# A change to a kernel

A Trainium2 kernel in raw Bass for eight cores. Each change is traced through the code before it is run; then its result is given, and at the end why.

## The inputs

From the reference program:

~~~python
D_MODEL = 2048
BATCH = 4
SEQ = 2048
DEPTH = 1
DEC_BATCH = 128
DEC_SEQ = 1
N_META = 16
D_SSD = D_MODEL
SSD_HEADDIM = 64
SSD_HEADS = D_SSD // SSD_HEADDIM
SSD_GROUPS = 4
SSD_STATE = 128
SSD_CONV = 4
D_SC = D_MODEL
SC_CONV = 3
CHUNK = 128
EPS = 1e-5
D_GN = SSD_GROUPS * SSD_STATE
D_XBC = D_SSD + 2 * D_GN
D_MIX = D_SSD + D_SC
SPLITS = (D_SSD, D_SSD + D_XBC, D_SSD + D_XBC + SSD_HEADS,
          D_SSD + D_XBC + SSD_HEADS + D_SC, D_SSD + D_XBC + SSD_HEADS + 2 * D_SC,
          D_SSD + D_XBC + SSD_HEADS + 3 * D_SC)
D_IN_PROJ = D_SSD + D_XBC + SSD_HEADS + 4 * D_SC
def setup_inputs(seed: int = 0) -> dict:
    key = jax.random.key(seed)
    ks = jax.random.split(key, 20)
    f32 = jnp.float32
    x_prompt = jax.random.normal(ks[0], (BATCH, SEQ, D_MODEL), f32)
    x_sample = jax.random.normal(ks[1], (DEC_BATCH, DEC_SEQ, D_MODEL), f32)
    state_ssm = 0.1 * jax.random.normal(ks[2], (DEPTH, DEC_BATCH, SSD_HEADS, SSD_HEADDIM, SSD_STATE), f32)
    state_ssd_conv = jax.random.normal(ks[3], (DEPTH, DEC_BATCH, SSD_CONV - 1, D_XBC), f32)
    state_short_conv = jax.random.normal(ks[4], (DEPTH, DEC_BATCH, SC_CONV - 1, D_SC), f32)
    meta_tokens = jax.random.normal(ks[5], (N_META, D_MODEL), f32)
    norm_w = 1.0 + 0.02 * jax.random.normal(ks[6], (DEPTH, D_MODEL), f32)
    w_in = jax.random.normal(ks[7], (DEPTH, D_MODEL, D_IN_PROJ), f32) * D_MODEL ** -0.5
    conv_ssd_w = jax.random.normal(ks[8], (DEPTH, SSD_CONV, D_XBC), f32) * SSD_CONV ** -0.5
    conv_ssd_b = 0.02 * jax.random.normal(ks[9], (DEPTH, D_XBC), f32)
    dt0 = jnp.exp(jax.random.uniform(ks[10], (DEPTH, SSD_HEADS), f32) * (math.log(0.1) - math.log(0.001)) + math.log(0.001))
    dt_bias = dt0 + jnp.log(-jnp.expm1(-dt0))
    a_log = jnp.log(jax.random.uniform(ks[11], (DEPTH, SSD_HEADS), f32, 1.0, 16.0))
    d_skip = 1.0 + 0.1 * jax.random.normal(ks[12], (DEPTH, SSD_HEADS), f32)
    ssd_norm_w = 1.0 + 0.02 * jax.random.normal(ks[13], (DEPTH, D_SSD), f32)
    conv_sc_w = jax.random.normal(ks[14], (DEPTH, SC_CONV, D_SC), f32) * SC_CONV ** -0.5
    sc_norm_w = 1.0 + 0.02 * jax.random.normal(ks[15], (DEPTH, D_SC), f32)
    w_out = jax.random.normal(ks[16], (DEPTH, D_MIX, D_MODEL), f32) * D_MIX ** -0.5
    final_norm_w = 1.0 + 0.02 * jax.random.normal(ks[17], (D_MODEL,), f32)
    return {"x_prompt": x_prompt, "x_sample": x_sample, "state_ssm": state_ssm,
            "state_ssd_conv": state_ssd_conv, "state_short_conv": state_short_conv,
            "meta_tokens": meta_tokens, "norm_w": norm_w, "w_in": w_in, "conv_ssd_w": conv_ssd_w,
            "conv_ssd_b": conv_ssd_b, "dt_bias": dt_bias, "a_log": a_log, "d_skip": d_skip,
            "ssd_norm_w": ssd_norm_w, "conv_sc_w": conv_sc_w, "sc_norm_w": sc_norm_w,
            "w_out": w_out, "final_norm_w": final_norm_w}
~~~

## The kernel

This version passes the check below. Parts that the changes do not touch are left out, as marked.

~~~python
import numpy as np
from contextlib import ExitStack
import concourse.bass as bass
import concourse.mybir as mybir
from concourse.bass_utils import run_bass_kernel_spmd
F32 = mybir.dt.float32
BF16 = mybir.dt.bfloat16
AF = mybir.ActivationFunctionType
ALU = mybir.AluOpType
AX = mybir.AxisListType
D = 2048
NE = 1056
HALO0, OWN0 = 16, 32
# ... lines 14 to 17 left out
HALVES = [(32, 544), (544, 1056)]
# ... lines 19 to 23 left out
        self.value, self.after = 0, {}
# ... lines 25 to 27 left out
        self.after[key] = self.value
# ... lines 29 to 32 left out
        self.after[key] = self.value
        return self.handle, 16
    def at(self, *key):
        return self.handle, (self.known[self.name][key] if self.known else 1)
# ... lines 37 to 52 left out
        for (c0, c1) in spans:
# ... lines 54 to 60 left out
def build(known=None):
# ... lines 62 to 88 left out
    JOBS, BLOCKS, OF_JOB, BANK_BEFORE, SLOT, SLOT_BEFORE = jobs_and_blocks()
    JP, JX, JZ, JS = 0, 20, 44, 60
# ... lines 91 to 93 left out
    with ExitStack() as es:
        E = es.enter_context
        def sig(name):
            s = Sig(E(nc.semaphore(name)), name, known)
            sigs[name] = s
            return s
        def sb(name, shape, dt):
            return E(nc.sbuf_tensor("s_" + name, shape, dt))
# ... lines 102 to 107 left out
        d_scr, d_copy, d_fin = sig("d_scr"), sig("d_copy"), sig("d_fin")
        d_rows = [sig("d_rows%d" % b) for b in range(2)]
        d_wout = [sig("d_wout%d" % b) for b in range(2)]
        d_res = [sig("d_res%d" % b) for b in range(9)]
        d_y = sig("d_y")
        bar = sig("bar")
# ... lines 114 to 119 stand in the diff
        pe_buf, act_buf, dve_buf = sig("pe_buf"), sig("act_buf"), sig("dve_buf")
        pe_rows, act_rows = sig("pe_rows"), sig("act_rows")
        pe_ssd, act_ssd, dve_ssd, pool_ssd = sig("pe_ssd"), sig("act_ssd"), sig("dve_ssd"), sig("pool_ssd")
        pe_smp, act_smp, dve_smp = sig("pe_smp"), sig("act_smp"), sig("dve_smp")
        pe_sum, act_sq = sig("pe_sum"), sig("act_sq")
# ... lines 125 to 136 left out
        post_t = sb("post", [128, 24, NE], BF16)
        post = [post_t[:, ct, :] for ct in range(24)]
# ... lines 139 to 142 left out
        gi = sb("gi", [128, 16896], BF16)
        gbc = gi[:, 0:4096].bitcast(F32)
        hnb = [gi[:, 12288 + 2048 * b:14336 + 2048 * b] for b in range(2)]
# ... lines 146 to 156 stand in the diff
        Sb = sb("Sb", [128, 2048], BF16)
        hnTP = post_t[:, 8:24, :]
        St = [post_t[:, 16 + 4 * k:20 + 4 * k, :].rearrange("p a b -> p (a b)").bitcast(F32)[:, 0:2048]
              .rearrange("p (j n) -> p j n", j=16) for k in range(2)]
        cm = sb("cm", [128, 512], F32)
# ... lines 162 to 171 stand in the diff
        dtb_bc, alog_bc = hvec[:, 0:32], hvec[:, 32:64]
        a_bc = sb("a_bc", [128, 32], F32)
        wdt = sb("wdt", [128, 16, 32], BF16)
        dtP = sb("dtP", [128, 8, 32], F32)
        dtaP = sb("dtaP", [128, 8, 32], F32)
        dtO, dtaO = dtP, dtaP
# ... lines 178 to 185 stand in the diff
        svraw = sb("svraw", [128, 16, 16, 3], F32)
        svacc = sb("svacc", [128, 48], F32)
        tsb = sb("tsb", [128, 16, 16], F32)
        xlastP = sb("xlastP", [128, 24, 3], F32)
# ... lines 190 to 196 stand in the diff
        rs16 = sb("rs16", [128, 2, 16], F32)
        smp_f = sb("smp_f", [128, 2048], F32)
        xin = [gi[:, 4096 + 4096 * b:8192 + 4096 * b].bitcast(F32) for b in range(2)] + [Sf, smp_f]
        BtokP = smp_f[:].bitcast(BF16).rearrange("p (c n) -> p c n", c=8)
        xddP = [post[4 + b][:, 0:1024] for b in range(2)]
        sxp = smp_f[:, 0:384].rearrange("p (a b) -> p a b", a=24)
        decx, dtx, xdts, ysT = [smp_f[:, 384 + 256 * i:640 + 256 * i].rearrange("p (a b) -> p a b", a=16) for i in range(4)]
        yg_s = smp_f[:, 1408:1920].rearrange("p (q a b) -> p q a b", q=2, a=16)
        sacc = smp_f[:, 1920:2048].rearrange("p (a b) -> p a b", a=2)
        ps = E(nc.psum_tensor("ps", [128, 4096], F32))
# ... lines 207 to 215 left out
        def bank(i):
# ... lines 217 to 226 stand in the diff
            return cvec[:, 96 + ct:97 + ct]
# ... lines 228 to 299 left out
        def dt_pe(e, batch):
            src, tok0 = (hnTP, 0) if batch == "P" else (hnT, OWN0)
# ... lines 302 to 312 left out
        def dt_dve_sum(e, batch):
            e.wait_ge(*pe_dt.at(batch))
            e.wait_ge(*dve_init.at("a"))
            for n, (R, dt, dta, sums) in enumerate(dt_places(batch)):
                w = sums.shape[1]
                e.tensor_tensor(out=dt[0:R], in0=sums, in1=dtb_bc[0:R, :].unsqueeze(1).to_broadcast([R, w, 32]), op=ALU.add).then_inc(*dve_dt("sum", batch, n))
        def dt_act(e, batch):
            places = dt_places(batch)
            for n, (R, dt, dta, sums) in enumerate(places):
                e.wait_ge(*dve_dt.at("sum", batch, n))
                e.activation(out=dt[0:R], in_=dt[0:R], func=AF.Exp).then_inc(*act_dt("exp", batch, n))
            for n, (R, dt, dta, sums) in enumerate(places):
                e.wait_ge(*act_dt.at("exp", batch, n))
                e.activation(out=dt[0:R], in_=dt[0:R], func=AF.Ln, bias=1.0).then_inc(*act_dt("ln", batch, n))
        def dt_dve(e, batch):
            for n, (R, dt, dta, sums) in enumerate(dt_places(batch)):
                w = sums.shape[1]
                e.wait_ge(*act_dt.at("ln", batch, n))
                if batch == "P":
# ... lines 332 to 344 stand in the diff
                e.wait_ge(*pe_mm.at(OF_JOB[SLOT_BEFORE[j]][-1]))
            e.dma_start(out=Wp[:, 2048 * s:2048 * (s + 1)], in_=w_cols[col_tile(col)]).then_inc(*d_w[s].dma(j))
        def proj_steps_pe(e, n):
            j, kind, c0, c1, bk = BLOCKS[n]
            s, src = SLOT[j], (hnTP if kind == "P" else hnT)
# ... lines 350 to 378 left out
        def conv_evict_act(e, j, n):
            _, kind, c0, c1, bk = BLOCKS[n]
            rb, ct = j % 2, JOBS[j][1]
# ... lines 382 to 387 left out
        def conv_tap_act(e, j):
            ct, rb = JOBS[j][1], j % 2
# ... lines 390 to 460 left out
        def btok_act(e, j):
            e.wait_ge(*pe_pre.at("turned", j))
            e.copy(out=BtokP[:, :, 128 * j:128 * (j + 1)], in_=turned).then_inc(*act_pre("btok", j))
# ... lines 464 to 481 left out
        def first_act(e, j):
            ct = JOBS[j][1]
            e.wait_ge(*pe_pre.at("state", j))
            e.copy(out=Sf[:, 128 * ct:128 * (ct + 1)], in_=bank(5)[:, 0:128]).then_inc(*act_pre("first", j))
            if j == JX - 1:
                e.wait_ge(*act_pre.at("first", j))
                e.copy(out=Sb[:], in_=Sf[:]).then_inc(*act_pre("sb"))
        BUFS = [("x", scv[:, i, 1536 * h:1536 * (h + 1)], 12, i, h) for i in range(3) for h in range(2)]
        BUFS += [("v", ssc[:, i, :], 16, i, 0) for i in range(2)]
        def buffers_sp(e, r):
            kind, src, n, i, h = BUFS[r]
# ... lines 493 to 496 left out
            e.dma_start(out=xin[r % 2][0:16, 0:128 * n], in_=src).then_inc(*d_xin[r % 2].dma("buf", r))
# ... lines 498 to 500 left out
        def buffers_pe(e, r):
            kind, src, n, i, h = BUFS[r]
            pv = bank(7)[:, 0:16 * n].rearrange("p (j t) -> p j t", j=n)
            e.wait_ge(*d_xin[r % 2].at("buf", r))
            if r >= 1:
                e.wait_ge(*act_buf.at(r - 1))
            else:
                e.wait_ge(*dve_dt.at("sum", "O", 2))
            for j in range(n):
                ins = e.transpose(out=pv[:, j, :], in_=xin[r % 2][0:16, 128 * j:128 * (j + 1)], identity=identf[0:16, 0:16])
            ins.then_inc(*pe_buf(r))
        def buffers_act(e, r):
            kind, src, n, i, h = BUFS[r]
            pv = bank(7)[:, 0:16 * n].rearrange("p (j t) -> p j t", j=n)
            e.wait_ge(*pe_buf.at(r))
            if kind == "x":
                e.copy(out=sraw[:, 12 * h:12 * (h + 1), :, i], in_=pv).then_inc(*act_buf(r))
            else:
# ... lines 519 to 661 stand in the diff
            if i < 7:
                e.wait_ge(*dve_ssd.at("add", i, 3))
                e.copy(out=Sb[:], in_=Sf[:]).then_inc(*act_ssd("sb", i))
            yield
        def ssd_mt_dve(e, i, g):
            c0 = chunk(i)[0]
            ab = g % 2
# ... lines 669 to 729 stand in the diff
            for q in range(4):
                if q >= 2:
                    e.wait_ge(*act_ssd.at("fin", q - 2))
                for j in range(4 * q, 4 * q + 4):
                    ins = e.transpose(out=bank(5 + q % 2)[:, 128 * (j % 4):128 * (j % 4 + 1)], in_=Sf[:, 128 * j:128 * (j + 1)], identity=identf)
                ins.then_inc(*pe_ssd("fin", q))
        def fin_act(e):
            for q in range(4):
                e.wait_ge(*pe_ssd.at("fin", q))
                e.copy(out=stgf[:, 512 * q:512 * (q + 1)], in_=bank(5 + q % 2)).then_inc(*act_ssd("fin", q))
# ... lines 740 to 779 stand in the diff
            k = b % 2
# ... lines 781 to 786 left out
            e.dma_start(out=Bc[k], in_=scr[b:b + 1, :].to_broadcast([128, 1024])).then_inc(*d_bc[k].dma(b))
        def bctok_sp(e):
            e.wait_ge(*act_smp.at("bc", 1))
            e.dma_start(out=scr, in_=bctok[0:16, :]).then_inc(*d_scr.dma())
            e.wait_ge(*d_scr.at())
        def smp_sp(e):
            e.wait_ge(*dve_ssd.at("add", 7, 3))
# ... lines 794 to 822 left out
        def z_copy_act(e, n):
            j, kind, c0, c1, bk = BLOCKS[n]
# ... lines 825 to 838 left out
        def zn_act(e, k):
            if 0 <= k < 32:
                half, i = k // 16, k % 16
                c0, c1 = HALVES[half]
# ... lines 843 to 849 left out
        def zn_pe(e, k):
            if 0 <= k < 32:
                half, i = k // 16, k % 16
# ... lines 853 to 856 left out
        def zn_dve(e, k):
            if k in (15, 31):
                half = k // 16
                c0, c1 = 512 * half, 512 * (half + 1)
                e.wait_ge(*pe_zn.at(k))
                e.tensor_scalar(out=rstz[:, c0:c1], in0=bank(7), scalar1=1.0 / D, scalar2=EPS, op0=ALU.mult, op1=ALU.add).then_inc(*dve_zn("mean", half))
# ... lines 863 to 865 left out
            elif 38 <= k < 54:
                i = k - 38
                e.wait_ge(*dve_zn.at("rstd"))
                e.scalar_tensor_tensor(out=post[i][:, OWN0:NE], in0=post[i][:, OWN0:NE], scalar=cvec[:, 120 + i:121 + i],
                                       in1=rstz, op0=ALU.mult, op1=ALU.mult).then_inc(*dve_zn("tile", i))
        def sc_square_act(e, f):
            for half, (c0, c1) in enumerate(HALVES):
# ... lines 873 to 885 stand in the diff
                e.activation(out=acc[1][:, c0:c1], in_=acc[1][:, c0:c1], func=AF.Sqrt).then_inc(*act_norm("root", half))
        def sc_norm_dve(e):
            e.wait_ge(*dve_gate.at("sc", OF_JOB[JS + 63][2]))
            for half, (c0, c1) in enumerate(HALVES):
                e.wait_ge(*pe_sum.at(15, half))
                e.tensor_scalar(out=acc[1][:, c0:c1], in0=bank(5 + half), scalar1=1.0 / D, scalar2=EPS, op0=ALU.mult, op1=ALU.add).then_inc(*dve_norm("mean", half))
            for half, (c0, c1) in enumerate(HALVES):
                e.wait_ge(*act_norm.at("root", half))
                e.reciprocal(out=acc[1][:, c0:c1], in_=acc[1][:, c0:c1]).then_inc(*dve_norm("rstd", half))
        def sc_norm_tile_dve(e, f):
            if f == 0:
                e.wait_ge(*dve_norm.at("rstd", 1))
            e.scalar_tensor_tensor(out=ysc[f][:, OWN0:NE], in0=ysc[f][:, OWN0:NE], scalar=cvec[:, 184 + f:185 + f],
                                   in1=acc[1][:, OWN0:NE], op0=ALU.mult, op1=ALU.mult).then_inc(*dve_norm("tile", f))
        def c_act(e, j, n):
            _, kind, c0, c1, bk = BLOCKS[n]
# ... lines 902 to 909 left out
        def h_dve(e, j, n):
            _, kind, c0, c1, bk = BLOCKS[n]
# ... lines 912 to 1113 left out
            e.tensor_tensor(out=oa, in0=oa, in1=bank(n % 6)[0:R, 0:width], op=ALU.add).then_inc(*dve_out("sum", p, ti))
# ... lines 1115 to 1147 left out
        def tensor_program(e):
# ... lines 1149 to 1160 left out
            for j in range(2, JZ):
# ... lines 1162 to 1165 left out
                if j <= JX + 1:
                    turn_pe(e, j - 2)
                if 7 <= j <= JX + 2:
                    state_pe(e, j - 3)
                if 2 <= j <= 18 and j % 2 == 0:
# ... lines 1171 to 1181 stand in the diff
                        next(gate, None)
            fin_pe(e)
            for j in range(JS, JS + 64):
                for b, n in enumerate(OF_JOB[j]):
# ... lines 1186 to 1195 left out
        def scalar_program(e):
            e.wait_ge(*d_cm.at())
            e.copy(out=identb[:], in_=identf).then_inc(*act_init("consts"))
            for t in range(8):
                hn_act(e, t)
                if t:
                    hn_act_out(e, t - 1)
# ... lines 1203 to 1212 stand in the diff
                        dt_act(e, "P")
                    conv_evict_act(e, j, OF_JOB[j][1])
# ... lines 1215 to 1217 left out
                conv_tap_act(e, j)
                if j == 3:
# ... lines 1220 to 1246 stand in the diff
                    z_silu_act(e, 2 * i + 1)
# ... lines 1248 to 1276 left out
        def vector_program(e):
# ... lines 1278 to 1289 left out
            for j in range(JP, JZ):
# ... lines 1291 to 1296 left out
                if j == 26:
# ... lines 1298 to 1303 stand in the diff
            sconv_dve(e)
# ... lines 1305 to 1401 left out
    triL = np.triu(np.ones((128, 128), np.float32))
    triU = np.tril(np.ones((128, 128), np.float32), -1)
# ... lines 1404 to 1438 left out
        b, half = c // 2, c % 2
# ... lines 1440 to 1465 left out
        b, half = c // 2, c % 2
# ... lines 1467 to 1478 left out
~~~

## The check

Each version is built for the chip and then run in the instruction-level simulator with its race detector on. The run must end, and the outputs must be finite and agree with the reference within bounds. A version can fail by a data race, a semaphore race, a deadlock, NaN or inf, wrong values, a read of memory that it has not written, or a refusal by the build. The simulator fills memory that was never written with NaN and refuses most reads of bytes that still belong to an earlier tile.

## Change 1, to the kernel above

~~~diff
--- before.py
+++ after.py
@@ -114,6 +114,7 @@
         act_init, dve_init = sig("act_init"), sig("dve_init")
         act_hn, dve_hn, pe_tr = sig("act_hn"), sig("dve_hn"), sig("pe_tr")
         act_dt, dve_dt, pe_dt = sig("act_dt"), sig("dve_dt"), sig("pe_dt")
+        pe_sums, act_sums, dve_sums = sig("pe_sums"), sig("act_sums"), sig("dve_sums")
         pe_mm, act_ev, dve_ev = sig("pe_mm"), sig("act_ev"), sig("dve_ev")
         act_conv, dve_conv = sig("act_conv"), sig("dve_conv")
         pe_pre, act_pre, dve_pre = sig("pe_pre"), sig("act_pre"), sig("dve_pre")
@@ -146,11 +147,12 @@
         decT = [gi[:, 4160 + 1024 * b:5184 + 1024 * b].rearrange("p (r l) -> p r l", r=8) for b in range(2)]
         MT = [gi[:, 6208 + 1024 * b:7232 + 1024 * b].rearrange("p (r l) -> p r l", r=8) for b in range(2)]
         CTe = [gi[:, 512 * b:512 * (b + 1)].rearrange("p (r l) -> p r l", r=4) for b in range(4)]
-        CBm = gi[:, 9216:9728].rearrange("p (g l) -> p g l", g=4)
-        xdt = gi[:, 9728:11776]
-        xdd = gi[:, 11776:13824]
-        Btok = gi[:, 13824:14336]
-        zraw = [gi[:, 14336:16448].bitcast(F32), gi[:, 2048:4160].bitcast(F32)]
+        Eb = [gi[:, 8256 + 512 * b:8768 + 512 * b].rearrange("p (r l) -> p r l", r=4) for b in range(2)]
+        CBm = gi[:, 9280:9792].rearrange("p (g l) -> p g l", g=4)
+        xdt = gi[:, 9792:11840]
+        xdd = gi[:, 11840:13888]
+        Btok = gi[:, 13888:14400]
+        zraw = [gi[:, 14400:16512].bitcast(F32), gi[:, 2048:4160].bitcast(F32)]
         ysc_t = gi[:, 0:16896].rearrange("p (f t) -> p f t", f=16)
         ysc = [ysc_t[:, f, :] for f in range(16)]
         Sf = sb("Sf", [128, 2048], F32)
@@ -162,10 +164,9 @@
         identf, triL, triU, onesf = cm[:, 0:128], cm[:, 128:256], cm[:, 256:384], cm[:, 384:512]
         identb = sb("identb", [128, 128], BF16)
         onesb = sb("onesb", [128, 128], BF16)
-        triLb = sb("triLb", [128, 128], BF16)
-        dth_all = sb("dth_all", [128, 8, 2, 32], BF16)
-        penb = sb("penb", [128, 128], BF16)
-        negacs = sb("negacs", [128, 32], F32)
+        negacs = sb("negacs", [128, 8, 32], F32)
+        halo_f = sb("halo_f", [128, 2, 32], F32)
+        sel3 = sb("sel3", [96, 32], BF16)
         sq16 = sb("sq16", [128, 2, 16, 16], F32)
         cvec = sb("cvec", [128, 216], F32)
         hvec = sb("hvec", [128, 128], F32)
@@ -178,8 +179,6 @@
         dtH = sb("dtH", [16, 2, 32], F32)
         dtS = sb("dtS", [16, 2, 32], F32)
         sm = sb("sm", [128, 8, 32], F32)
-        eacs = sb("eacs", [128, 32], BF16)
-        eacsT = sb("eacsT", [32, 128], BF16)
         ss = sb("ss", [128, 8], F32)
         sxraw = sb("sxraw", [128, 24, 16], F32)
         sraw = gi[:, 12288:15360].bitcast(F32).rearrange("p (a b c) -> p a b c", a=24, b=16)
@@ -190,7 +189,10 @@
         xlastE = sb("xlastE", [128, 24, 3], F32)
         vlast = sb("vlast", [128, 16, 2], F32)
         szs = sb("szs", [128, 16, 16], F32)
-        sqb = [sb("sqb%d" % b, [128, 512], BF16) for b in range(2)]
+        sq_b = sb("sq_b", [128, 1024], BF16)
+        sqb = [sq_b[:, 512 * b:512 * (b + 1)] for b in range(2)]
+        acsT3 = sq_b[0:96, :].rearrange("p (c l) -> p c l", c=8)
+        cd_all = tsb[:].rearrange("p a b -> p (a b)").rearrange("p (c h) -> p c h", c=8)
         dAT = sb("dAT", [32, 2, 16], F32)
         ysn = sb("ysn", [128, 32, 16], BF16)
         junk = sb("junk", [128, 128], F32)
@@ -217,10 +219,8 @@
             return ps[:, 512 * i:512 * (i + 1)]
         def bank_bf(i):
             return ps[:, 512 * i:512 * (i + 1)].bitcast(BF16)
-        b1bf = bank_bf(1)
         xtok_ps = ps[:, 1024:2048].bitcast(BF16).rearrange("p (c t) -> p c t", c=16)
-        btok_ps = bank_bf(0)[:, 0:512].rearrange("p (g t) -> p g t", g=4)
-        sm_ps = bank(1)[:, 128:224]
+        btok_ps = bank_bf(1)[:, 0:512].rearrange("p (g t) -> p g t", g=4)
         def cw(i, ct):
             return cvec[:, 24 * i + ct:24 * i + ct + 1]
         def cb_(ct):
@@ -332,13 +332,51 @@
                     e.tensor_scalar(out=dt[0:R], in0=dt[0:R], scalar1=hvec[:, 64:65], scalar2=None, op0=ALU.mult).then_inc(*dve_dt("mask"))
                     e.wait_ge(*dve_dt.at("mask"))
                 e.tensor_tensor(out=dta[0:R], in0=dt[0:R], in1=a_bc[0:R, :].unsqueeze(1).to_broadcast([R, w, 32]), op=ALU.mult).then_inc(*dve_dt("dta", batch, n))
-            if batch == "O":
-                e.wait_ge(*dve_dt.at("dta", "O", 0))
-                e.tensor_copy(out=dth_all[:, :, 0, :], in_=dtaO[:]).then_inc(*dve_dt("high"))
-                e.wait_ge(*dve_dt.at("high"))
-                e.tensor_copy(out=sm[:], in_=dth_all[:, :, 0, :]).then_inc(*dve_dt("high32"))
-                e.wait_ge(*dve_dt.at("high32"))
-                e.tensor_tensor(out=dth_all[:, :, 1, :], in0=dtaO[:], in1=sm[:], op=ALU.subtract).then_inc(*dve_dt("low"))
+        acs3 = gi[:, 0:768].rearrange("p (c r) -> p c r", c=8)
+        acr = gi[:, 1024:1536].bitcast(F32).rearrange("p (c h) -> p c h", c=8)
+        sums7 = bank(7)[:, 0:256].rearrange("p (c h) -> p c h", c=8)
+        def sums_pe(e, part):
+            flat = dtaO[:].rearrange("p c h -> p (c h)")
+            if part == 0:
+                e.wait_ge(*dve_dt.at("dta", "O", 2))
+                e.matmul(bank(7)[:, 0:256], lhsT=triU, rhs=flat, start=True, stop=True)
+                e.matmul(bank(7)[:, 256:512], lhsT=onesf, rhs=flat, start=True, stop=True).then_inc(*pe_sums(part))
+            elif part == 1:
+                e.wait_ge(*act_sums.at("total"))
+                e.matmul(bank(7)[:, 0:256], lhsT=triL, rhs=flat, start=True, stop=True)
+                e.matmul(bank(7)[0:16, 256:288], lhsT=triU[0:16, 0:16], rhs=dtH[:, 1, :], start=True, stop=True)
+                e.matmul(bank(7)[:, 288:320], lhsT=onesf[0:16, :], rhs=dtH[:, 1, :], start=True, stop=True).then_inc(*pe_sums(part))
+            else:
+                e.wait_ge(*dve_sums.at("low"))
+                e.wait_ge(*act_sums.at("htotal"))
+                for c in range(8):
+                    ins = e.transpose(out=bank_bf(7)[0:96, 128 * c:128 * (c + 1)], in_=acs3[:, c, :], identity=identb[:])
+                ins.then_inc(*pe_sums(part))
+        def sums_act(e, part):
+            e.wait_ge(*pe_sums.at(part))
+            if part == 0:
+                e.activation(out=sm[:], in_=sums7, func=AF.Exp).then_inc(*act_sums("end"))
+                e.activation(out=cd_all, in_=bank(7)[:, 256:512].rearrange("p (c h) -> p c h", c=8), func=AF.Exp).then_inc(*act_sums("total"))
+            elif part == 1:
+                e.activation(out=negacs[:], in_=sums7, func=AF.Copy, scale=-1.0).then_inc(*act_sums("negacs"))
+                e.activation(out=halo_f[0:16, 0, :], in_=bank(7)[0:16, 256:288], func=AF.Exp).then_inc(*act_sums("hend"))
+                e.activation(out=halo_f[:, 1, :], in_=bank(7)[:, 288:320], func=AF.Exp).then_inc(*act_sums("htotal"))
+            else:
+                e.copy(out=acsT3, in_=bank_bf(7)[0:96, :].rearrange("p (c l) -> p c l", c=8)).then_inc(*act_sums("acsT3"))
+        def sums_dve(e, part):
+            if part == 0:
+                e.wait_ge(*act_sums.at("end"))
+                e.tensor_tensor(out=sm[:], in0=sm[:], in1=dtO[:], op=ALU.mult).then_inc(*dve_sums("w2"))
+            else:
+                e.wait_ge(*act_sums.at("htotal"))
+                e.tensor_tensor(out=halo_f[0:16, 0, :], in0=halo_f[0:16, 0, :], in1=dtH[:, 0, :], op=ALU.mult).then_inc(*dve_sums("hw2"))
+                e.tensor_scalar(out=acr, in0=negacs[:], scalar1=-1.0, scalar2=None, op0=ALU.mult).then_inc(*dve_sums("acs"))
+                for k, name in enumerate(("high", "mid", "low")):
+                    e.wait_ge(*dve_sums.at("acs" if k == 0 else "rest%d" % k))
+                    e.tensor_copy(out=acs3[:, :, 32 * k:32 * k + 32], in_=acr).then_inc(*dve_sums(name))
+                    if k < 2:
+                        e.wait_ge(*dve_sums.at(name))
+                        e.tensor_tensor(out=acr, in0=acr, in1=acs3[:, :, 32 * k:32 * k + 32], op=ALU.subtract).then_inc(*dve_sums("rest%d" % (k + 1)))
         def w_pool(e, j):
             s, col = SLOT[j], JOBS[j][2]
             if SLOT_BEFORE[j] is not None:
@@ -519,143 +557,111 @@
                 e.copy(out=svraw[:, :, :, i], in_=pv).then_inc(*act_buf(r))
         def chunk(i):
             if i < 0:
-                return HALO0, 16, dtH[:, 0, :], dtH[:, 1, :]
-            return OWN0 + 128 * i, 128, dtO[:, i, :], dtaO[:, i, :]
-        def quarter(g, hh):
-            qq = 2 * g + hh
-            return qq % 4, (0 if qq % 2 == 0 else 2), (1 if qq % 2 == 0 else 3)
+                return HALO0, 16, dtH[:, 0, :], halo_f[0:16, 0, :], halo_f[:, 1, :]
+            return OWN0 + 128 * i, 128, dtO[:, i, :], sm[:, i, :], cd_all[:, i, :]
+        STATE_BANK = (0, 1, 4, 5)
         def ssd_seg_pe(e, i, g):
-            dth = dth_all[:, i, :, :]
-            for r in range(8):
-                h = 8 * g + r
-                outp = bank(4 + r // 4)[:, 128 * (r % 4):128 * (r % 4 + 1)]
-                if r % 4 == 0:
-                    if g == 0 and i >= 0:
-                        e.wait_ge(*dve_ssd.at("add", i - 1, 3))
-                    if g >= 1:
-                        e.wait_ge(*act_ssd.at("dec", i, g - 1, r // 4))
-                for hl in range(2):
-                    e.matmul(outp, lhsT=dth[:, hl, h:h + 1].to_broadcast([128, 128]), rhs=triLb[:], start=(hl == 0), stop=False)
-                ins = e.matmul(outp, lhsT=identb[:], rhs=penb[:], start=False, stop=True)
-                if r % 4 == 3:
-                    ins.then_inc(*pe_ssd("seg", i, g, r // 4))
-        def ssd_cte_pe(e, i, g):
-            for hh in range(2):
-                cbi, eb, yb = quarter(g, hh)
-                if (g, hh) == (0, 0):
-                    e.wait_ge(*act_ssd.at("btok", i))
-                if (g, hh) == (0, 1):
-                    e.wait_ge(*dve_ssd.at("xdt", i))
-                if g >= 1:
-                    e.wait_ge(*dve_ssd.at("cte", i, g - 1, hh))
-                for r4 in range(4):
-                    h = 8 * g + 4 * hh + r4
-                    ins = e.matmul(bank(eb)[:, 128 * r4:128 * (r4 + 1)], lhsT=identb[0:32, h:h + 1].to_broadcast([32, 128]),
-                                   rhs=eacsT[:], start=True, stop=True)
-                ins.then_inc(*pe_ssd("e", i, g, hh))
+            for half in range(2):
+                if g == 0 and i == 0:
+                    e.wait_ge(*act_sums.at("acsT3"))
+                if g == 0:
+                    e.wait_ge(*dve_ssd.at("add", i - 1, 2 + half))
+                else:
+                    e.wait_ge(*act_ssd.at("dec", i, g - 1, half))
+                for r in range(4):
+                    h = 8 * g + 4 * half + r
+                    ins = e.matmul(bank(4 + half)[:, 128 * r:128 * (r + 1)], lhsT=sel3[:, h:h + 1].to_broadcast([96, 128]),
+                                   rhs=acsT3[:, i, :], start=True, stop=True)
+                ins.then_inc(*pe_ssd("seg", i, g, half))
         def ssd_y_pe(e, i, g):
             ab = g % 2
             e.wait_ge(*dve_ssd.at("mt", i, g))
             for hh in range(2):
-                cbi, eb, yb = quarter(g, hh)
+                q = 2 * g + hh
                 e.wait_ge(*dve_ssd.at("cte", i, g, hh))
                 if g >= 1:
                     e.wait_ge(*dve_ssd.at("y", i, g - 1, hh))
+                elif hh == 0:
+                    e.wait_ge(*dve_ssd.at("cbm", i))
+                else:
+                    e.wait_ge(*act_ssd.at("btok", i))
                 for t2 in range(2):
                     tt = 2 * hh + t2
-                    yps = bank(yb)[:, 128 * t2:128 * (t2 + 1)]
+                    yps = bank(hh)[:, 128 * t2:128 * (t2 + 1)]
                     for hp in range(2):
                         r = 2 * tt + hp
                         h = 8 * g + r
                         e.matmul(yps[64 * hp:64 * hp + 64, :], lhsT=xdt[:, 64 * h:64 * h + 64], rhs=MT[ab][:, r, :], start=True, stop=False)
-                        ins = e.matmul(yps[64 * hp:64 * hp + 64, :], lhsT=Sb[:, 64 * h:64 * h + 64], rhs=CTe[cbi][:, r - 4 * hh, :], start=False, stop=True)
+                        ins = e.matmul(yps[64 * hp:64 * hp + 64, :], lhsT=Sb[:, 64 * h:64 * h + 64], rhs=CTe[q % 4][:, r - 4 * hh, :], start=False, stop=True)
                 ins.then_inc(*pe_ssd("y", i, g, hh))
+        def ssd_xtok_pe(e, i):
+            c0, L = chunk(i)[0:2]
+            if i >= 0:
+                e.wait_ge(*dve_ssd.at("xdd" if i == 0 else "xdt", i - 1))
+            for ct in range(16):
+                ins = e.transpose(out=xtok_ps[0:L, ct, :], in_=post[ct][:, c0:c0 + L], identity=identb[:])
+            ins.then_inc(*pe_ssd("xtok", i))
         def ssd_pe(e, i):
-            c0, L, dt_ap, dta_ap = chunk(i)
+            c0, L = chunk(i)[0:2]
             with_y = i >= 0
-            if i >= 0:
-                e.wait_ge(*dve_ssd.at("add", i - 1, 3))
-                e.wait_ge(*act_ssd.at("btok", i - 1))
-            e.matmul(sm_ps[0:L, 0:32], lhsT=triU[0:L, 0:L], rhs=dta_ap, start=True, stop=True)
-            ins = e.matmul(sm_ps[:, 32:64], lhsT=onesf[0:L, :], rhs=dta_ap, start=True, stop=True)
-            if with_y:
-                ins = e.matmul(sm_ps[0:L, 64:96], lhsT=triL[0:L, 0:L], rhs=dta_ap, start=True, stop=True)
-            ins.then_inc(*pe_ssd("sums", i))
-            if with_y:
+            if i < 0:
+                ssd_xtok_pe(e, i)
+            else:
+                e.wait_ge(*dve_ssd.at("add", i - 1, 0))
                 for g in range(4):
                     ins = e.matmul(bank(0)[:, 128 * g:128 * (g + 1)], lhsT=post[16 + g][:, c0:c0 + 128],
                                    rhs=post[20 + g][:, c0:c0 + 128], start=True, stop=True)
                 ins.then_inc(*pe_ssd("cb", i))
-            for ct in range(16):
-                ins = e.transpose(out=xtok_ps[0:L, ct, :], in_=post[ct][:, c0:c0 + L], identity=identb[:])
-            ins.then_inc(*pe_ssd("xtok", i))
-            yield 4
-            if with_y:
-                e.wait_ge(*act_ssd.at("negacs", i))
-                e.transpose(out=b1bf[0:32, 0:128], in_=eacs[:], identity=identb[:]).then_inc(*pe_ssd("eacst", i))
-                e.wait_ge(*dve_ssd.at("cbm", i))
+                e.wait_ge(*dve_ssd.at("add", i - 1, 1))
             for g in range(4):
                 ins = e.transpose(out=btok_ps[0:L, g, :], in_=post[16 + g][:, c0:c0 + L], identity=identb[:])
             ins.then_inc(*pe_ssd("btok", i))
-            yield 0
+            yield 4
             if with_y:
                 ssd_seg_pe(e, i, 0)
                 ssd_seg_pe(e, i, 1)
                 yield 4
-                e.wait_ge(*act_ssd.at("eacst", i))
-                ssd_cte_pe(e, i, 0)
+                ssd_y_pe(e, i, 0)
                 ssd_seg_pe(e, i, 2)
                 yield 4
-                ssd_cte_pe(e, i, 1)
-                ssd_y_pe(e, i, 0)
-                yield 4
+                ssd_y_pe(e, i, 1)
                 ssd_seg_pe(e, i, 3)
-                ssd_cte_pe(e, i, 2)
-                yield 0
-                ssd_y_pe(e, i, 1)
-                ssd_cte_pe(e, i, 3)
                 yield 4
                 ssd_y_pe(e, i, 2)
                 ssd_y_pe(e, i, 3)
-                yield 0
-                e.wait_ge(*dve_ssd.at("y", i, 3, 1))
+                yield 4
             e.wait_ge(*act_ssd.at("btok", i))
+            if i < 7:
+                ssd_xtok_pe(e, i + 1)
             e.wait_ge(*dve_ssd.at("xdd", i))
             for g in range(4):
-                e.matmul(bank(2 + g), lhsT=Btok[0:L, 128 * g:128 * (g + 1)], rhs=xdd[0:L, 512 * g:512 * (g + 1)],
+                if with_y and g < 2:
+                    e.wait_ge(*dve_ssd.at("y", i, 3, g))
+                if with_y and g >= 2:
+                    e.wait_ge(*act_ssd.at("dec", i, 3, g - 2))
+                e.matmul(bank(STATE_BANK[g]), lhsT=Btok[0:L, 128 * g:128 * (g + 1)], rhs=xdd[0:L, 512 * g:512 * (g + 1)],
                          start=True, stop=True).then_inc(*pe_ssd("state", i, g))
             yield 4
         def ssd_dec_act(e, i, g):
             ab = g % 2
-            for r in range(8):
-                h = 8 * g + r
-                if r % 4 == 0:
-                    e.wait_ge(*pe_ssd.at("seg", i, g, r // 4))
-                    if r == 0 and g >= 2:
-                        e.wait_ge(*dve_ssd.at("mt", i, g - 2))
-                ins = e.activation(out=decT[ab][:, r, :], in_=bank(4 + r // 4)[:, 128 * (r % 4):128 * (r % 4 + 1)],
-                                   func=AF.Exp, bias=negacs[:, h:h + 1])
-                if r % 4 == 3:
-                    ins.then_inc(*act_ssd("dec", i, g, r // 4))
+            for half in range(2):
+                e.wait_ge(*pe_ssd.at("seg", i, g, half))
+                if g >= 1:
+                    e.wait_ge(*dve_ssd.at("cte", i, g - 1, half))
+                e.activation(out=Eb[half], in_=bank(4 + half).rearrange("p (r l) -> p r l", r=4), func=AF.Exp).then_inc(*act_ssd("e", i, g, half))
+                if g >= 2 and half == 0:
+                    e.wait_ge(*dve_ssd.at("mt", i, g - 2))
+                for r in range(4):
+                    h = 8 * g + 4 * half + r
+                    ins = e.activation(out=decT[ab][:, 4 * half + r, :], in_=bank(4 + half)[:, 128 * r:128 * (r + 1)],
+                                       func=AF.Exp, bias=negacs[:, i, h:h + 1])
+                ins.then_inc(*act_ssd("dec", i, g, half))
         def ssd_act(e, i):
-            c0, L, dt_ap, dta_ap = chunk(i)
-            with_y = i >= 0
-            dend, cd = sm[0:L, 1, :], sm[:, 2, :]
-            e.wait_ge(*pe_ssd.at("sums", i))
-            if i >= 0:
-                e.wait_ge(*dve_ssd.at("w2", i - 1))
-                e.wait_ge(*pool_ssd.at(i - 1))
-            e.activation(out=dend, in_=sm_ps[0:L, 0:32], func=AF.Exp).then_inc(*act_ssd("dend", i))
-            e.activation(out=cd, in_=sm_ps[:, 32:64], func=AF.Exp).then_inc(*act_ssd("cd", i))
-            if with_y:
-                e.activation(out=eacs[:], in_=sm_ps[:, 64:96], func=AF.Exp).then_inc(*act_ssd("eacs", i))
-                e.activation(out=negacs[:], in_=sm_ps[:, 64:96], func=AF.Copy, scale=-1.0).then_inc(*act_ssd("negacs", i))
-                e.wait_ge(*pe_ssd.at("eacst", i))
-                e.copy(out=eacsT[:], in_=b1bf[0:32, 0:128]).then_inc(*act_ssd("eacst", i))
+            L = chunk(i)[1]
             e.wait_ge(*pe_ssd.at("btok", i))
             e.copy(out=Btok[0:L, :], in_=btok_ps[0:L].rearrange("p g t -> p (g t)")).then_inc(*act_ssd("btok", i))
-            if with_y:
-                e.wait_ge(*act_ssd.at("negacs", i))
+            yield
+            if i >= 0:
                 for g in range(4):
                     ssd_dec_act(e, i, g)
                     yield
@@ -669,61 +675,64 @@
             e.wait_ge(*act_ssd.at("dec", i, g, 1))
             if g >= 2:
                 e.wait_ge(*pe_ssd.at("y", i, g - 2, 1))
-            e.tensor_tensor(out=MT[ab], in0=decT[ab], in1=CBm[:, g, :].unsqueeze(1).to_broadcast([128, 8, 128]), op=ALU.mult).then_inc(*dve_ssd("mt", i, g))
+            e.scalar_tensor_tensor(out=MT[ab], in0=decT[ab], scalar=1.0, in1=CBm[:, g, :].unsqueeze(1).to_broadcast([128, 8, 128]),
+                                   op0=ALU.min, op1=ALU.mult).then_inc(*dve_ssd("mt", i, g))
+        def ssd_cte_dve(e, i, g):
+            c0 = chunk(i)[0]
             for hh in range(2):
-                cbi, eb, yb = quarter(g, hh)
-                e.wait_ge(*pe_ssd.at("e", i, g, hh))
-                e.tensor_tensor(out=CTe[cbi], in0=bank(eb).rearrange("p (r l) -> p r l", r=4),
-                                in1=post[20 + g][:, c0:c0 + 128].unsqueeze(1).to_broadcast([128, 4, 128]), op=ALU.mult).then_inc(*dve_ssd("cte", i, g, hh))
+                e.wait_ge(*act_ssd.at("e", i, g, hh))
+                if g >= 2:
+                    e.wait_ge(*pe_ssd.at("y", i, g - 2, hh))
+                e.tensor_tensor(out=CTe[(2 * g + hh) % 4], in0=Eb[hh], in1=post[20 + g][:, c0:c0 + 128].unsqueeze(1).to_broadcast([128, 4, 128]),
+                                op=ALU.mult).then_inc(*dve_ssd("cte", i, g, hh))
         def ssd_y_dve(e, i, g):
             c0 = chunk(i)[0]
             for hh in range(2):
-                cbi, eb, yb = quarter(g, hh)
                 e.wait_ge(*pe_ssd.at("y", i, g, hh))
                 for t2 in range(2):
                     ct = 4 * g + 2 * hh + t2
-                    yps = bank(yb)[:, 128 * t2:128 * (t2 + 1)]
+                    yps = bank(hh)[:, 128 * t2:128 * (t2 + 1)]
                     ins = e.scalar_tensor_tensor(out=post[ct][:, c0:c0 + 128], in0=post[ct][:, c0:c0 + 128], scalar=cvec[:, 200 + ct:201 + ct],
                                                  in1=yps, op0=ALU.mult, op1=ALU.add)
                 ins.then_inc(*dve_ssd("y", i, g, hh))
         def ssd_dve(e, i):
-            c0, L, dt_ap, dta_ap = chunk(i)
+            c0, L, dt_ap, w2 = chunk(i)[0:4]
             with_y = i >= 0
-            dend, w2 = sm[0:L, 1, :], sm[0:L, 3, :]
             xt3 = xtok_ps[0:L].rearrange("p c t -> p (c t)").rearrange("p (h q) -> p h q", h=32)
+            e.wait_ge(*pe_ssd.at("xtok", i))
+            e.tensor_tensor(out=xdd[0:L, :].rearrange("p (h q) -> p h q", h=32), in0=xt3,
+                            in1=w2.unsqueeze(2).to_broadcast([L, 32, 64]), op=ALU.mult).then_inc(*dve_ssd("xdd", i))
             if with_y:
                 e.wait_ge(*pe_ssd.at("cb", i))
                 e.tensor_tensor(out=CBm, in0=bank(0).rearrange("p (g l) -> p g l", g=4),
                                 in1=triL.unsqueeze(1).to_broadcast([128, 4, 128]), op=ALU.mult).then_inc(*dve_ssd("cbm", i))
-            e.wait_ge(*act_ssd.at("dend", i))
-            e.tensor_tensor(out=w2, in0=dt_ap, in1=dend, op=ALU.mult).then_inc(*dve_ssd("w2", i))
-            e.wait_ge(*pe_ssd.at("xtok", i))
-            e.wait_ge(*dve_ssd.at("w2", i))
-            e.tensor_tensor(out=xdd[0:L, :].rearrange("p (h q) -> p h q", h=32), in0=xt3,
-                            in1=w2.unsqueeze(2).to_broadcast([L, 32, 64]), op=ALU.mult).then_inc(*dve_ssd("xdd", i))
-            if with_y:
                 e.tensor_tensor(out=xdt[0:L, :].rearrange("p (h q) -> p h q", h=32), in0=xt3,
                                 in1=dt_ap.unsqueeze(2).to_broadcast([L, 32, 64]), op=ALU.mult).then_inc(*dve_ssd("xdt", i))
-                e.wait_ge(*act_ssd.at("eacst", i))
+                e.wait_ge(*dve_ssd.at("xdt", i))
+                ssd_cte_dve(e, i, 0)
                 ssd_mt_dve(e, i, 0)
+                ssd_cte_dve(e, i, 1)
                 ssd_mt_dve(e, i, 1)
                 ssd_y_dve(e, i, 0)
+                ssd_cte_dve(e, i, 2)
                 ssd_mt_dve(e, i, 2)
                 ssd_y_dve(e, i, 1)
+                ssd_cte_dve(e, i, 3)
                 ssd_mt_dve(e, i, 3)
                 ssd_y_dve(e, i, 2)
                 ssd_y_dve(e, i, 3)
-            sb0 = 2
             e.wait_ge(*pool_ssd.at(i))
             for g in range(4):
                 e.wait_ge(*pe_ssd.at("state", i, g))
-                e.tensor_tensor(out=Sf[:, 512 * g:512 * (g + 1)], in0=Sf[:, 512 * g:512 * (g + 1)], in1=bank(sb0 + g), op=ALU.add).then_inc(*dve_ssd("add", i, g))
+                e.tensor_tensor(out=Sf[:, 512 * g:512 * (g + 1)], in0=Sf[:, 512 * g:512 * (g + 1)], in1=bank(STATE_BANK[g]), op=ALU.add).then_inc(*dve_ssd("add", i, g))
         def ssd_pool(e, i):
-            e.wait_ge(*act_ssd.at("cd", i))
             if i >= 0:
                 e.wait_ge(*act_ssd.at("sb", i - 1))
+            else:
+                e.wait_ge(*act_pre.at("sb"))
+                e.wait_ge(*act_sums.at("htotal"))
             e.tensor_tensor(out=Sf[:].rearrange("p (h q) -> p h q", h=32), in0=Sf[:].rearrange("p (h q) -> p h q", h=32),
-                            in1=sm[:, 2, :].unsqueeze(2).to_broadcast([128, 32, 64]), op=ALU.mult).then_inc(*pool_ssd(i))
+                            in1=chunk(i)[4].unsqueeze(2).to_broadcast([128, 32, 64]), op=ALU.mult).then_inc(*pool_ssd(i))
         def fin_pe(e):
             e.wait_ge(*dve_ssd.at("add", 7, 3))
             e.wait_ge(*act_ev.at(OF_JOB[JS][0] - 1))
@@ -740,40 +749,44 @@
         def fin_sp(e):
             e.wait_ge(*act_ssd.at("fin", 3))
             e.dma_start(out=ssm_fin.rearrange("(j p) n -> p j n", p=128), in_=stgf.rearrange("p (j n) -> p j n", j=16)).then_inc(*d_fin.dma())
-        def smp_prep_pe(e):
-            e.wait_ge(*act_smp.at("da"))
-            for q in range(2):
-                src = dtS[:, 1, :] if q == 0 else dtS[:, 0, :]
-                ins = e.transpose(out=bank(4)[0:32, 16 * q:16 * (q + 1)], in_=src, identity=identf[0:16, 0:16])
-            ins.then_inc(*pe_smp("dat"))
+        def spread_pe(e, part):
+            if part == 0:
+                e.wait_ge(*act_smp.at("da"))
+                e.wait_ge(*act_buf.at(len(BUFS) - 1))
+                for q in range(2):
+                    ins = e.transpose(out=bank(7)[0:32, 16 * q:16 * (q + 1)], in_=dtS[:, 1 - q, :], identity=identf[0:16, 0:16])
+                ins.then_inc(*pe_smp("dat"))
+                return
             e.wait_ge(*act_smp.at("dat"))
             for q in range(2):
-                pv = bank(4 + q)[:, 0:256].rearrange("p (j b) -> p j b", j=16)
+                pv = bank(7)[:, 256 * q:256 * q + 256].rearrange("p (j b) -> p j b", j=16)
                 for j in range(16):
                     for hp in range(2):
                         h = 2 * j + hp
                         ins = e.matmul(pv[64 * hp:64 * hp + 64, j, :], lhsT=identf[0:32, h:h + 1].to_broadcast([32, 64]),
                                        rhs=dAT[:, q, :], start=True, stop=True)
-                ins.then_inc(*pe_smp("spread", q))
+            ins.then_inc(*pe_smp("spread"))
+        def spread_act(e, part):
+            if part == 0:
+                e.wait_ge(*pe_smp.at("dat"))
+                e.copy(out=dAT[:].rearrange("h q b -> h (q b)"), in_=bank(7)[0:32, 0:32]).then_inc(*act_smp("dat"))
+                return
+            e.wait_ge(*pe_smp.at("spread"))
+            for q in range(2):
+                e.copy(out=(decx if q == 0 else dtx), in_=bank(7)[:, 256 * q:256 * q + 256].rearrange("p (j b) -> p j b", j=16)).then_inc(*act_smp("spread", q))
+        def bc_pe(e):
             for q in range(8):
-                if q % 4 == 0:
-                    e.wait_ge(*act_smp.at("spread", q // 4))
                 ins = e.transpose(out=bank(4 + q // 4)[0:16, 128 * (q % 4):128 * (q % 4 + 1)], in_=sxp[:, 16 + q, :], identity=identf)
                 if q % 4 == 3:
                     ins.then_inc(*pe_smp("bc", q // 4))
             e.wait_ge(*act_smp.at("bc", 1))
-        def smp_prep_act(e):
-            e.activation(out=dtS[:, 1, :], in_=dtS[:, 1, :], func=AF.Exp).then_inc(*act_smp("da"))
-            e.wait_ge(*pe_smp.at("dat"))
-            e.copy(out=dAT[:].rearrange("h q b -> h (q b)"), in_=bank(4)[0:32, 0:32]).then_inc(*act_smp("dat"))
-            for q in range(2):
-                e.wait_ge(*pe_smp.at("spread", q))
-                e.copy(out=(decx if q == 0 else dtx), in_=bank(4 + q)[:, 0:256].rearrange("p (j b) -> p j b", j=16)).then_inc(*act_smp("spread", q))
+        def bc_act(e):
             for q in range(2):
                 e.wait_ge(*pe_smp.at("bc", q))
                 e.copy(out=bctok[0:16, 512 * q:512 * (q + 1)], in_=bank(4 + q)[0:16, :]).then_inc(*act_smp("bc", q))
         def smp_prep_dve(e):
             e.wait_ge(*act_smp.at("spread", 1))
+            e.wait_ge(*act_conv.at("ssilu"))
             e.tensor_tensor(out=xdts, in0=sxp[:, 0:16, :], in1=dtx, op=ALU.mult).then_inc(*dve_smp("xdt"))
             e.memset(ysT.rearrange("p a b -> p (a b)"), 0.0).then_inc(*dve_smp("clear"))
         def smp_load_sp(e, b):
@@ -873,13 +886,13 @@
                 e.wait_ge(*dve_gate.at("sc", OF_JOB[JS + 4 * f + 3][2]))
                 if f >= 1:
                     e.wait_ge(*pe_sum.at(f - 1, half))
-                e.activation(out=sqb[half][:], in_=ysc[f][:, c0:c1], func=AF.Square).then_inc(*act_sq(f, half))
+                e.activation(out=sqb[half], in_=ysc[f][:, c0:c1], func=AF.Square).then_inc(*act_sq(f, half))
         def sc_sum_pe(e, f):
             for half in range(2):
                 e.wait_ge(*act_sq.at(f, half))
                 if f == 0:
                     e.wait_ge(*act_ssd.at("fin", 3))
-                e.matmul(bank(5 + half), lhsT=onesb[:], rhs=sqb[half][:], start=(f == 0), stop=(f == 15)).then_inc(*pe_sum(f, half))
+                e.matmul(bank(5 + half), lhsT=onesb[:], rhs=sqb[half], start=(f == 0), stop=(f == 15)).then_inc(*pe_sum(f, half))
         def sc_norm_act(e):
             for half, (c0, c1) in enumerate(HALVES):
                 e.wait_ge(*dve_norm.at("mean", half))
@@ -1171,11 +1184,15 @@
                     hn_pe(e, 8 + (j - 2) // 2)
                 if j == 25:
                     dt_pe(e, "O")
-                if 29 <= j < 37:
-                    buffers_pe(e, j - 29)
+                if j in (28, 30, 32):
+                    sums_pe(e, (j - 28) // 2)
+                if 33 <= j < 41:
+                    buffers_pe(e, j - 33)
+                if j >= 41 and j < 43:
+                    spread_pe(e, j - 41)
             barrier(e, 0, "pe")
             gate = z_steps_pe(e)
-            smp_prep_pe(e)
+            bc_pe(e)
             for i in range(-1, 8):
                 for room in ssd_pe(e, i):
                     for _ in range(room if i >= 0 else 0):
@@ -1203,10 +1220,20 @@
             hn_act_out(e, 7)
             e.wait_ge(*d_const.at(1))
             e.copy(out=onesb[:], in_=onesf)
-            e.copy(out=triLb[:], in_=triL)
-            e.activation(out=penb[:], in_=triU, func=AF.Copy, scale=-30000.0)
+            for k in range(3):
+                e.copy(out=sel3[32 * k:32 * k + 32, :], in_=identf[32 * k:32 * k + 32, 32 * k:32 * k + 32])
             e.activation(out=a_bc[:], in_=alog_bc, func=AF.Exp).then_inc(*act_init("a"))
             for j in range(JP, JZ):
+                if 3 <= j <= 6:
+                    btok_act(e, j - 3)
+                if 8 <= j <= JX + 3:
+                    first_act(e, j - 4)
+                if j in (29, 31, 33):
+                    sums_act(e, (j - 29) // 2)
+                if 34 <= j < 42:
+                    buffers_act(e, j - 34)
+                if 42 <= j < 44:
+                    spread_act(e, j - 42)
                 if j < 2:
                     conv_evict_act(e, j, OF_JOB[j][0])
                     if j == 0:
@@ -1220,27 +1247,24 @@
                     decay_act(e)
                 if j >= 1:
                     conv_silu_act(e, j - 1)
-                if 3 <= j <= 6:
-                    btok_act(e, j - 3)
-                if 8 <= j <= JX + 3:
-                    first_act(e, j - 4)
                 if 1 <= j <= 17 and j % 2:
                     hn_act(e, 8 + (j - 1) // 2)
                 if 3 <= j <= 19 and j % 2:
                     hn_act_out(e, 8 + (j - 3) // 2)
                 if j == 26:
                     dt_act(e, "O")
-                if 30 <= j < 38:
-                    buffers_act(e, j - 30)
+                if j == 29:
+                    e.wait_ge(*dve_dt.at("dta", "O", 1))
+                    e.activation(out=dtS[:, 1, :], in_=dtS[:, 1, :], func=AF.Exp).then_inc(*act_smp("da"))
             conv_silu_act(e, JZ - 1)
             sconv_act(e)
             barrier(e, 0, "act")
-            smp_prep_act(e)
+            bc_act(e)
             gate = iter(range(OF_JOB[JZ][0], OF_JOB[JS][0]))
             for i in range(-1, 8):
                 for part, _ in enumerate(ssd_act(e, i)):
                     if i >= 0:
-                        for _ in range((0, 1, 1, 3, 1)[part]):
+                        for _ in range((1, 0, 1, 1, 2, 1)[part]):
                             z_copy_act(e, next(gate))
                 if i >= 0:
                     z_silu_act(e, 2 * i)
@@ -1298,6 +1322,10 @@
                     dt_dve_sum(e, "O")
                 if j == 27:
                     dt_dve(e, "O")
+                if j == 30:
+                    sums_dve(e, 0)
+                if j == 31:
+                    sums_dve(e, 1)
                 conv_dve(e, j)
                 if 1 <= j <= 17 and j % 2:
                     hn_dve(e, 8 + (j - 1) // 2)
~~~

### Trace

1. The hunks in order.
 - Semaphores `pe_sums`, `act_sums`, `dve_sums` are added.
 - `gi` is repacked: `Eb` is added, and `CBm`, `xdt`, `xdd`, `Btok`, `zraw[0]` move up 64.
 - `negacs` becomes [128,8,32], and `halo_f` and `sel3` are new. `triLb`, `dth_all`, `penb`, `eacs`, `eacsT` are removed.
 - `sqb` becomes slices of `sq_b`, which also holds `acsT3`. `cd_all` aliases `tsb`.
 - `btok_ps` moves from bank 0 to bank 1, and `sm_ps` is dropped.
 - `sums_pe/act/dve` are new, on bank 7, `acs3` and `acr`.
 - The SSD functions change: state banks 0, 1, 4, 5; y in banks 0, 1; xtok one chunk ahead in banks 2, 3.
 - The Pool decay reads `cd_all`.
 - The sample spread moves to bank 7, split into `spread_*` and `bc_*`.
 - `sqb[half]` loses its `[:]`.
 - The engine programs take the new schedule: sums at j = 28 to 33, buffers shifted by 4, spread at 41 to 43.

2. Space. Removed bytes per partition: `triLb` 256, `dth_all` 1024, `penb` 256, old `negacs` 128, `eacs` 64, `eacsT` 256, in all 1984. Added: `negacs` 1024, `halo_f` 256, `sel3` 64, in all 1344. `sq_b` equals the two old `sqb`. The total shrinks. In `gi`, `MT` ends at 8256, `Eb` spans 8256–9280, `CBm` ends at 9792, `xdt` at 11840, `xdd` at 13888, `Btok` at 14400 and `zraw[0]` at 16512, below 16896. No overlap.

3. Operand legality. `acsT3` has 96 partitions and `sel3` 96, so K agrees. `sel3[32k:32k+32]` copies identity blocks from equal partitions on ScalarE. The change's bf16 PSUM writes are PE transposes into unit-step runs of 128, which the Trainium skill's PSUM page gives as landing at their own addresses. Pool reads only SBUF. These close.

4. Who fills the new names? `sm` gets Exp from `sums_act(0)`, then `w2` from DVE. `halo_f[:,1,:]` and `halo_f[0:16,0,:]` come from `sums_act(1)`, then `hw2`. DVE's own later wait on "acs" is for the third increment of `dve_sums`, after "w2" and "hw2", so both have finished before `ssd_dve` reads them. `cd_all` is read by Pool behind "htotal", later than "total" in the same semaphore. Other uses of `tsb` stand in omitted lines.

5. SSD hazards, i = 0. Bank 0 `cb` waits `add(-1,0)`; bank 1 `btok` waits `add(-1,1)`; seg on banks 4 and 5 waits `add(-1,2+half)`. y in bank 0 waits "cbm" and in bank 1 waits "btok". `ssd_xtok_pe(1)` waits "xdt" 0, behind "xdd" 0. State 0 and 1 wait the last y reads; state 4 and 5 wait "dec" 3. At i = 7 no xtok is issued, matching the last DVE trip. Each bank is handed over.

6. SSD buffers. `CTe[(2g+hh)%4]` is rewritten at g = 2 behind `y(i,0,hh)`; at g = 0 of the next chunk DVE has already waited on every y of the former. `Eb[half]` waits `cte(i,g-1,half)`; at g = 0 it depends on seg, which waits `add(i-1,·)`, issued after all cte. `decT` waits "mt" at g ≥ 2. `Btok` at i+1 is written after `pe btok`, behind state i, and PE matmuls complete in program order by the TensorE page. These hold.

7. Deadlock in the new early chain? PE j=28 part 0 → ACT j=29 → PE j=30 part 1 → ACT j=31 → DVE j=31 "low" → PE j=32 part 2 → ACT j=33. The spread goes PE 41 → ACT 42 → PE 42 → ACT 43. Every wait points to an earlier trip or to an increment already queued. No cycle in the printed lines.

8. Bank 7 within the sums. Part 1 overwrites behind `act_sums.at("total")`, the last read of part 0. Part 2 overwrites behind `act_sums.at("htotal")`, the last read of part 1. Part 2 writes 8 × 128 bf16 columns, the full 2 KiB of bank 7 on 96 partitions, and `sums_act(2)` copies all of it with `e.copy(out=acsT3, in_=bank_bf(7)[0:96, :]...)`, incrementing `act_sums("acsT3")`.

9. Who next writes bank 7, and behind which wait? PE at j=33 calls `buffers_pe(e, 0)`. Its pv is `bank(7)[:, 0:192]`. Its waits are `d_xin[0].at("buf", 0)` and, in the else branch, `dve_dt.at("sum", "O", 2)`. The latter was met back at j=25 or 26, before `sums_pe(0)` even ran. Neither names `act_sums`. The only PE wait on "acsT3" stands in `ssd_seg_pe`, after the barrier.

10. Could another wait order it? On ScalarE the copy stands at the head of trip j=33, and `pe_sums(2)` is its only gate. PE at j=33 has projection blocks first, whose bank waits are in omitted lines. The printed ACT evictions of job j stand in trip j, after `sums_act`. A PE wait on ACT would have to name an increment from trip 33 or later to cover the copy, while a bank reused at job 33 would naturally name an eviction of an earlier block. The DMA into `xin[0]` has partly omitted waits, but its buffer is `gi[4096:8192]`, unrelated to `acsT3`. Nothing printed orders the copy before the transpose.

11. The overlap in numbers. ACT reads partitions 0–95, bytes 0–2047 of bank 7; the PE transposes write fp32 columns 0–191, bytes 0–767, of the same partitions. The PSUM page says that a TensorE write and a ScalarE access to one bank and quadrant collide unless a semaphore separates them. Later buffers close: r = 1 waits `act_buf.at(0)`. `spread_pe(0)` waits `act_buf.at(7)`.

12. Remaining places. `acs3` and `acr` lie in the old `gbc` range, written by DVE at j=31 after its last `hn_dve` at j=17. The `dtS` exponent follows `sums_act(0)`, which depends on "dta" O 2. `decx` and `dtx` land in `smp_f` long after the last `BtokP` read by `state_pe`.

13. Forecast: the riskiest access is the bank 7 transpose of `buffers_pe(0)` at j=33 against the `acsT3` copy; the printed lines leave it unordered. The remainder closes apart from omitted uses of `tsb`, `sq_b` and the projection waits. A race report on bank 7 is the likely first failure.

Verdict before the run: it fails with a data race (chance of passing: 14 in 100).

### Result

The version failed with a data race.

~~~text
PsumBankConflict: PSUM bank conflict (core 0): PE WRITE(ps) and the earlier Activation READ(ps) both use PSUM bank 7, partitions 0-31, and nothing orders them: the earlier instruction is Activation instruction #251 and engine PE is only synchronized with Activation instructions through #246.
Prior Instruction I-10734 : ACT TensorCopy out=[dt.bfloat16@s_sq_b_set:[[1024, 96], [1, 1024]]] in=[dt.bfloat16@ps_set+7168:[[8192, 96], [1, 1024]]]  update:S[act_sums]++1
Current Instruction I-2501 :  PE Matmult out=[dt.float32@ps_set+3584:[[4096, 128], [1, 16]]] in=[dt.float32@s_cm_set:[[512, 16], [1, 16]], dt.float32@s_gi_set+2048:[[8448, 16], [1, 128]]] start_tensor_calc=True stop_tensor_calc=True is_transpose=True tile_size=(32, 128) tile_position=(0, 0) 
~~~

## Trying a fix

Step 9 found this fault. Activation #251 is the `acsT3` copy out of bank 7; the PE transpose of `buffers_pe(e, 0)` writes that bank while PE is synchronized only through #246. The wait for `dve_dt` "sum" is stale once the sums occupy the bank; `act_sums.at("acsT3")` names the last reader.

~~~diff
--- before.py
+++ after.py
@@ -544,5 +544,5 @@
                 e.wait_ge(*act_buf.at(r - 1))
             else:
-                e.wait_ge(*dve_dt.at("sum", "O", 2))
+                e.wait_ge(*act_sums.at("acsT3"))
             for j in range(n):
                 ins = e.transpose(out=pv[:, j, :], in_=xin[r % 2][0:16, 128 * j:128 * (j + 1)], identity=identf[0:16, 0:16])
~~~

The copy's own increment now precedes the first buffer transpose. The dropped wait is covered, since `sums_pe` already waited for the later "dta" count of `dve_dt`. No cycle appears: the copy heads ScalarE trip 33 and needs only `pe_sums(2)` from PE trip 32. No space changes. The remaining risk is a second fault in omitted uses of `tsb` or `sq_b`, which the early stop could have hidden. Chance of passing: 77 in 100.

The patched version produced NaN or inf.

~~~text
NonfiniteError: dt.float32@ps_set+2304:[[4096, 128], [1, 128]]_acted has 787 nonfinite elements, 4.803466796875%
~~~

### A second try, on top of the first

The first fault is gone, and one that it hid now shows. The tensor starts at fp32 column 2304 = 4 × 512 + 256: bank 4, r = 2, in `ssd_dec_act`; 787 of 128 × 128 elements are nonfinite. There `Exp` takes acs[l] - acs[s]. Since acs falls with l, the masked half l < s has a positive argument, which can pass about 88, where fp32 overflows. The former `penb` matmul added -30000 there first; `ALU.min` clips only after the overflow. This repair caps the argument at 0 before `Exp`, yet after `Eb` has read the unmasked bank. ScalarE can do it in place: `Relu` gives max(acs[s] - acs[l], 0), and `Exp` with scale -1.0 follows. The bias, and so `negacs`, then needs the sign of acs; `acr` follows. Bank 5 has the same slip and the same cure.

~~~diff
--- before.py
+++ after.py
@@ -359,5 +359,5 @@
                 e.activation(out=cd_all, in_=bank(7)[:, 256:512].rearrange("p (c h) -> p c h", c=8), func=AF.Exp).then_inc(*act_sums("total"))
             elif part == 1:
-                e.activation(out=negacs[:], in_=sums7, func=AF.Copy, scale=-1.0).then_inc(*act_sums("negacs"))
+                e.activation(out=negacs[:], in_=sums7, func=AF.Copy, scale=1.0).then_inc(*act_sums("negacs"))
                 e.activation(out=halo_f[0:16, 0, :], in_=bank(7)[0:16, 256:288], func=AF.Exp).then_inc(*act_sums("hend"))
                 e.activation(out=halo_f[:, 1, :], in_=bank(7)[:, 288:320], func=AF.Exp).then_inc(*act_sums("htotal"))
@@ -371,5 +371,5 @@
                 e.wait_ge(*act_sums.at("htotal"))
                 e.tensor_tensor(out=halo_f[0:16, 0, :], in0=halo_f[0:16, 0, :], in1=dtH[:, 0, :], op=ALU.mult).then_inc(*dve_sums("hw2"))
-                e.tensor_scalar(out=acr, in0=negacs[:], scalar1=-1.0, scalar2=None, op0=ALU.mult).then_inc(*dve_sums("acs"))
+                e.tensor_scalar(out=acr, in0=negacs[:], scalar1=1.0, scalar2=None, op0=ALU.mult).then_inc(*dve_sums("acs"))
                 for k, name in enumerate(("high", "mid", "low")):
                     e.wait_ge(*dve_sums.at("acs" if k == 0 else "rest%d" % k))
@@ -652,9 +652,13 @@
                 if g >= 2 and half == 0:
                     e.wait_ge(*dve_ssd.at("mt", i, g - 2))
+                e.wait_ge(*act_ssd.at("e", i, g, half))
                 for r in range(4):
                     h = 8 * g + 4 * half + r
-                    ins = e.activation(out=decT[ab][:, 4 * half + r, :], in_=bank(4 + half)[:, 128 * r:128 * (r + 1)],
-                                       func=AF.Exp, bias=negacs[:, i, h:h + 1])
-                ins.then_inc(*act_ssd("dec", i, g, half))
+                    ins = e.activation(out=bank(4 + half)[:, 128 * r:128 * (r + 1)], in_=bank(4 + half)[:, 128 * r:128 * (r + 1)],
+                                       func=AF.Relu, scale=-1.0, bias=negacs[:, i, h:h + 1])
+                ins.then_inc(*act_ssd("cap", i, g, half))
+                e.wait_ge(*act_ssd.at("cap", i, g, half))
+                e.activation(out=decT[ab][:, 4 * half:4 * half + 4, :], in_=bank(4 + half).rearrange("p (r l) -> p r l", r=4),
+                             func=AF.Exp, scale=-1.0).then_inc(*act_ssd("dec", i, g, half))
         def ssd_act(e, i):
             L = chunk(i)[1]
~~~

Every `Exp` argument in `ssd_dec_act` is now at most 0, so masked entries become 1 and `CBm` zeroes them, while the kept half keeps its value. `Eb` is read first, and "dec" still follows the last read of the bank. The new "cap" count waits only on ScalarE's own earlier work, so no cycle arises, and no space is added. Remaining risks are the in-place PSUM write and wrong values or races further on that this stop hid. Chance of passing: 80 in 100.

The patched version passed the check.

The run confirms the cap: with it the nonfinite result is gone and the outputs agree with the reference; the patched version was not run on a chip. Both faults are cured. Given up is one activation per half for the decay: four `Relu` and an `Exp` stand for four `Exp`. The added waits on "e" and "cap" were not tested alone. `negacs` now holds plain acs, so its name should be mended. Where the try says that `Eb` is read first, it is the bank that is read first, by the `Exp` that fills `Eb`.

## Why change 1 failed

Two rules decide the case. The first stands on the Trainium skill's PSUM page: two engines on one bank and quadrant need a semaphore between them. Before the change the wait for "sum" was enough: by its name it covers the read of the dt sums, whose bank stands in omitted lines. By that page a chip is harmed too when the two overlap: PSUM_COLLISION and wrong data in the read. An earlier transpose would also overwrite the sums.

The second rule is that a mask, or a cap on the argument, must act before `Exp` when the masked argument can be large. A zero factor alone behind it turns inf into NaN. A minimum with 1.0 ahead of that factor, as in this change, may still give the right value, but the check refuses the nonfinite output of `Exp` itself. The run therefore does not show that the outputs of this version would have been wrong on a chip through this second fault. Before the change the penalty was already in the bank when `Exp` read it. The change had to drop it there, because the `Exp` that fills `Eb` reads the same bank and needs the masked half too. No chip run is shown.

The trace in hindsight. Step 9 decided the first failure: the waits of `buffers_pe(0)` are a DMA and "sum", neither of which names the copy. Step 11 is short in one place: its "of the same partitions" gives the PE write partitions 0–95, while the message shows the transpose writing 128 partitions. The overlap it argues from stands.

Step 10 rested on left-out projection waits. The first message settles that doubt: no such wait covers the copy.

Step 13's "The remainder closes" was wrong. No step tested the range of the unmasked `AF.Exp` ahead of `op0=ALU.min`, and the second run failed there. Step 1 lists `penb` as removed without asking what it had kept out of `Exp`. The doubts that step 13 kept over `tsb`, `sq_b` and the projection waits brought no failure: the patched version passed.

To carry over. When a change puts a new use of a PSUM bank before an existing user, check that the existing user's first access is ordered, by its own wait or through an earlier one, after the completion of the new last reader, and not only after the reader that used to come before it. When it moves a mask from before `Exp` to after it, check the largest argument that `Exp` now sees.
